# A change to a kernel

A Trainium2 kernel in Tile. Each change is traced through the code before it is run; then its result is given, and at the end why.

## The inputs

From the reference program:

~~~python
D_MODEL = 1024
BATCH = 1
SEQ = 1024
DEPTH = 1
SB_HEADS = 8
SB_HEAD_DIM = 64
MLA_HEADS = 8
QK_NOPE_DIM = 64
QK_ROPE_DIM = 32
V_HEAD_DIM = 64
Q_LORA_RANK = 256
KV_LORA_RANK = 128
SB_WIDTH = SB_HEADS * SB_HEAD_DIM
MLA_WIDTH = MLA_HEADS * V_HEAD_DIM
D_MIX = SB_WIDTH + MLA_WIDTH
IN_COLS = 3 * SB_WIDTH + Q_LORA_RANK + KV_LORA_RANK + QK_ROPE_DIM
D_FF = 2816
CONV_WIDTH = 3
PLE_DIM = 256
Q_BLOCK = 128
ROPE_THETA = 10000.0
NORM_EPS = 1e-6
MAX_POS_OFFSET = 4096
kernel_name = 'hybrid_stickbreak_mla_block'
_drawn_inputs = setup_inputs
def setup_inputs(seed: int = 0) -> dict:
    key = jax.random.key(seed)
    ks = jax.random.split(key, 24)
    f32 = jnp.float32
    def normal(k, shape, scale):
        return jax.random.normal(k, shape, f32) * scale
    def gain(k, shape):
        return 1.0 + 0.05 * jax.random.normal(k, shape, f32)
    L = DEPTH
    x = normal(ks[0], (BATCH, SEQ, D_MODEL), 1.0)
    p = normal(ks[1], (DEPTH, BATCH, SEQ, PLE_DIM), 1.0)
    offsets = jax.random.randint(ks[2], (BATCH, 1), 0, MAX_POS_OFFSET, dtype=jnp.int32)
    positions = offsets + jnp.arange(SEQ, dtype=jnp.int32)[None, :]
    return {
        'x': x,
        'p': p,
        'positions': positions,
        'w_in': normal(ks[3], (L, D_MODEL, IN_COLS), D_MODEL ** -0.5),
        'g_pre_mix': gain(ks[4], (L, D_MODEL)),
        'g_q_lat': gain(ks[5], (L, Q_LORA_RANK)),
        'w_q_up': normal(ks[6], (L, Q_LORA_RANK, MLA_HEADS * (QK_NOPE_DIM + QK_ROPE_DIM)), Q_LORA_RANK ** -0.5),
        'g_kv_lat': gain(ks[7], (L, KV_LORA_RANK)),
        'w_kv_up': normal(ks[8], (L, KV_LORA_RANK, MLA_HEADS * (QK_NOPE_DIM + V_HEAD_DIM)), KV_LORA_RANK ** -0.5),
        'g_grp_sb': gain(ks[9], (L, SB_WIDTH)),
        'g_grp_mla': gain(ks[10], (L, MLA_WIDTH)),
        'w_o': normal(ks[11], (L, D_MIX, D_MODEL), D_MIX ** -0.5),
        'g_post_mix': gain(ks[12], (L, D_MODEL)),
        'g_pre_ffn': gain(ks[13], (L, D_MODEL)),
        'w_up': normal(ks[14], (L, D_MODEL, 2 * D_FF), D_MODEL ** -0.5),
        'conv_w': normal(ks[15], (L, CONV_WIDTH, 2 * D_FF), CONV_WIDTH ** -0.5),
        'conv_b': normal(ks[16], (L, 2 * D_FF), 0.01),
        'w_down': normal(ks[17], (L, D_FF, D_MODEL), D_FF ** -0.5),
        'g_post_ffn': gain(ks[18], (L, D_MODEL)),
        'w_ple': normal(ks[19], (L, PLE_DIM, D_MODEL), PLE_DIM ** -0.5),
        'g_ple_gate': gain(ks[20], (L, D_MODEL)),
        'w_ple_gate': normal(ks[21], (L, D_MODEL, D_MODEL), D_MODEL ** -0.5),
        'b_ple_gate': normal(ks[22], (L, D_MODEL), 0.01),
        'g_post_ple': gain(ks[23], (L, D_MODEL)),
    }
def setup_inputs(seed=0):
    import zlib
    import numpy as np
    out = dict(_drawn_inputs(seed))
    spreads = {}
    factors = {'conv_b': 7.687, 'g_ple_gate': 6.068, 'b_ple_gate': 64.0}
    for name, (base, spread) in spreads.items():
        noise = np.random.default_rng([zlib.crc32(name.encode()), seed]).standard_normal(out[name].shape)
        drawn = base * np.exp(spread * noise) if base else spread * noise
        out[name] = __import__('jax').numpy.asarray(drawn.astype(out[name].dtype))
    for name, factor in factors.items():
        out[name] = (out[name] * factor).astype(out[name].dtype)
    return out
~~~

## The kernel

This version passes the check below. Parts that the changes do not touch are left out, as marked.

~~~python
import math
from contextlib import ExitStack
import concourse.bass as bass
import concourse.tile as tile
from concourse import mybir
from concourse.masks import make_identity
from concourse._compat import with_exitstack
F32 = mybir.dt.float32
F32R = mybir.dt.float32r
I32 = mybir.dt.int32
AF = mybir.ActivationFunctionType
ALU = mybir.AluOpType
AX = mybir.AxisListType
BF16 = mybir.dt.bfloat16
PSUM = bass.MemoryType.PSUM
P = 128
S = 1024
D = 1024
NT = 8
NK = 8
H = 512
HD = 64
DFF = 2816
NCH = DFF // P
EPS = 1e-6
NEG = -1.0e30
QL = 256
KVL = 128
ROPE = 32
LAT = QL + KVL + ROPE
QW = 96
MLA_SCALE = 96.0 ** -0.5
SB_RATE = 0.75
ML_RATE = (1.2, 0.8)
WO_RATE = (0.6, 0.6, 2.5)
AHEAD = 0.9
EMB_RATE = 1.0
LATER = (500, 0, 0, 2000)
NORM_GROUPS = (((0, 1), (2, 3)), ((0, 1, 2, 3),))
NORM_ACT = ((1, 3), ())
@with_exitstack
def tile_hybrid_block(ctx: ExitStack, tc: tile.TileContext, a: dict, out: bass.AP):
    nc = tc.nc
    act, dve, pool, pe, sp = nc.scalar, nc.vector, nc.gpsimd, nc.tensor, nc.sync
    const = ctx.enter_context(tc.tile_pool(name="const", bufs=1))
    stage = ctx.enter_context(tc.tile_pool(name="stage", bufs=1))
    dram = ctx.enter_context(tc.tile_pool(name="dram", bufs=1, space=bass.MemoryType.DRAM))
    o_dram = dram.tile([8, P, S], F32, name="o_dram")
    x1_dram = dram.tile([NT, P, D], F32, name="x1_dram")
    e_dram = dram.tile([NT, P, D], F32, name="e_dram")
    lat_dram = dram.tile([P, NT, LAT], F32, name="lat_dram")
    q_dram = dram.tile([4, P, NT, 2 * QW], F32, name="q_dram")
    k_dram = dram.tile([4, P, S], F32, name="k_dram")
    kr_dram = dram.tile([ROPE, S], F32, name="kr_dram")
    v_dram = dram.tile([P, NT, H], F32, name="v_dram")
    n0_dram = [dram.tile([2, P, H], F32, name=f"n0_dram{j}") for j in range(4)]
    p1_dram, u_dram = ([dram.tile([P, H], F32, name=f"{x}_dram{c}") for c in range(NCH)]
                       for x in ("p1", "u"))
    f_dram = [dram.tile([P, S], F32, name=f"f_dram{c}") for c in range(NCH)]
    ident = const.tile([P, P], F32, name="ident")
    make_identity(nc, ident)
    ident_r = const.tile([P, P], F32R, name="ident_r")
    ones_r = const.tile([P, 2], F32R, name="ones_r")
    mask_sb = const.tile([P, P], F32R, name="mask_sb")
    mask_ml = const.tile([P, P], F32R, name="mask_ml")
    one_f = const.tile([P, 2], F32, name="one_f")
# ... lines 67 to 69 left out
    def load_const(name, shape, dt=F32):
        t = const.tile(shape, dt, name="c_" + name)
        pool.dma_start(t, a[name])
        return t
    uid = [0]
    def nm(s):
        uid[0] += 1
        return f"{s}_{uid[0]}"
    def split(h, l, src, gain=None, on_pool=False):
        if gain is None:
            act.copy(h, src)
            (pool if on_pool else dve).tensor_tensor(l, src, h, ALU.subtract)
        else:
            act.activation(h, src, AF.Copy, scale=gain)
            dve.scalar_tensor_tensor(l, src, gain, h, ALU.mult, ALU.subtract)
    def load_w(src, width=512):
        w = stage.tile([P, 512], F32, tag="ws", name=nm("ws"), bufs=3)
        dst = w[:, :width]
        if len(src.shape) == 3:
            dst = dst.rearrange("p (a b) -> p a b", a=src.shape[1])
        sp.dma_start(dst, src)
        return w
    def split_w(src, width=512, gain=None, on_pool=False, where=None):
        w = load_w(src, width)
        wh = (where or stage).tile([P, 512], F32R, tag="wh", name=nm("wh"), bufs=4)
        wl = (where or stage).tile([P, 512], F32R, tag="wl", name=nm("wl"), bufs=4)
        split(wh[:, :width], wl[:, :width], w[:, :width], gain, on_pool)
        return wh, wl
    def mm3(ps, lh, ll, rh, rl, start, stop):
        pe.matmul(ps, lh, rh, start=start, stop=False)
        pe.matmul(ps, lh, rl, start=False, stop=False)
        pe.matmul(ps, ll, rh, start=False, stop=stop)
    def rstd_dve(small, ssq, count, n, tag, bufs=None):
        m = small.tile([P, n], F32, tag=tag + "m", name=nm(tag), bufs=bufs)
        y = small.tile([P, n], I32, tag=tag + "r", name=nm(tag), bufs=bufs)
        t = small.tile([P, n], F32, tag=tag + "t", name=nm(tag), bufs=bufs)
        dve.tensor_scalar(m, ssq, 1.0 / count, EPS, ALU.mult, ALU.add)
        dve.tensor_scalar(y, m.bitcast(I32), -0.5, float(0x5F3759DF), ALU.mult, ALU.add)
        y = y.bitcast(F32)
        for _ in range(3):
            if n == 1:
                dve.scalar_tensor_tensor(t, y, m, y, ALU.mult, ALU.mult)
            else:
                dve.tensor_tensor(t, y, y, ALU.mult)
                dve.tensor_tensor(t, t, m, ALU.mult)
            dve.tensor_scalar(t, t, -0.5, 1.5, ALU.mult, ALU.add)
            dve.tensor_tensor(y, y, t, ALU.mult)
        return y
    def rotate(eng, p_, x1, x2, cs, sn, shape):
        t = [p_.tile([P] + shape, F32, tag=f"rt{i}", name=nm("rt")) for i in range(2)]
        eng.tensor_tensor(t[0], x1, sn, ALU.mult)
        eng.tensor_tensor(t[1], x2, sn, ALU.mult)
        eng.tensor_tensor(x1, x1, cs, ALU.mult)
        eng.tensor_tensor(x2, x2, cs, ALU.mult)
        eng.tensor_tensor(x1, x1, t[1], ALU.subtract)
        eng.tensor_tensor(x2, x2, t[0], ALU.add)
    cos_t = const.tile([P, NT, 16], F32, name="cos_t")
    sin_t = const.tile([P, NT, 16], F32, name="sin_t")
    class Fill:
        def __init__(self):
            self.gens = []
            self.credit = 0.0
            self.free = True
        def add(self, g, later=0):
            self.gens.append((g, later))
        def one(self):
            g, later = self.gens[0]
            tc.cur_priority += later
            try:
                r = next(g)
                self.free = r is not None
                if r == "wait":
                    self.credit = 0.0
            except StopIteration:
                self.gens.pop(0)
                self.free = True
            tc.cur_priority -= later
        def step(self, amount=1.0):
            self.credit = self.credit + amount if self.gens else 0.0
            while self.credit >= 1.0 and self.gens:
                self.credit -= 1.0
                self.one()
        def settle(self):
            while self.gens and not self.free:
                self.one()
            self.credit = 0.0
        def drain(self):
            while self.gens:
                self.one()
            self.credit = 0.0
    fill = Fill()
    prepare = Fill()
    now = {}
    def bank():
        return now["bank"]()
    def tmp(dt=F32):
        return now["tmp"](dt)
    big_a = ctx.enter_context(tc.tile_pool(name="big_a", bufs=2, reuse_waits="tile"))
    sb_scope = ExitStack()
    scope_b = ExitStack()
    big_b = scope_b.enter_context(tc.tile_pool(name="big_b", bufs=2, reuse_waits="tile"))
    ata = sb_scope.enter_context(tc.tile_pool(name="attn_a", bufs=1, side="right",
                                              reuse_waits="tile"))
    hTh = [p_.tile([P, 4, S], F32R, tag="b", name=nm("hTh")) for p_ in (big_a, big_b)]
    hTl = [p_.tile([P, 4, S], F32R, tag="b", name=nm("hTl")) for p_ in (big_a, big_b)]
    def sb_tiles(c):
        ks = [ata.tile([P, S], F32R, tag=tag, name=nm(tag), bufs=2) for tag in ("ka", "kb")]
        vt = [ata.tile([P, NT, P], F32R, tag="v", name=nm("v"), bufs=3) for _ in range(2)]
        return {"c": c, "k": ks, "v": vt}
    def w_in_block(ci, k4):
        return a["w_in"][ci, :, k4 * 4:k4 * 4 + 4, :]
    def project(ci, consume, ths=(0, 1), ws=None):
        ws = ws or [split_w(w_in_block(ci, k4)) for k4 in range(2)]
        for th in ths:
# ... lines 184 to 195 left out
    def to_q(tiles):
        def consume(th, ps):
            if th == 0:
                tiles["q"] = (tile4("qa", 2), tile4("qb", 2))
                tiles["qz"] = [[high_q[e][(2 * tiles["c"] + g) % 3] for g in range(2)]
                               for e in range(2)]
            sl = slice(th * H, th * H + H)
            for e in range(2):
                q, z = tiles["q"][e], tiles["qz"][e][th]
                split(z[hs[e], :], q[hs[e], sl], ps[hs[e], :])
                act.copy(q[hs[1 - e], sl], ps[hs[e], :])
        return consume
    def to_k(tiles):
        def consume(th, ps):
            sl = slice(th * H, th * H + H)
            for e in range(2):
                k = tiles["k"][e]
                split(k[hs[e], sl], k[hs[1 - e], sl], ps[hs[e], :])
        return consume
    def to_v(tiles):
        def consume(th, ps):
            vr = ata.tile([P, H], F32, tag="vt", name=nm("vt"), bufs=2)
            act.copy(vr, ps)
            p2 = bank()
            for j in range(4):
                pe.transpose(p2[:, j * P:(j + 1) * P], vr[:, j * P:(j + 1) * P], ident)
            pv = p2.rearrange("p (j e d) -> p j e d", j=4, e=2)
            js = slice(th * 4, th * 4 + 4)
            for e in range(2):
                vt = tiles["v"][e]
                split(vt[:, js, 0:HD], vt[:, js, HD:2 * HD], pv[:, :, e, :])
        return consume
    pairs = [sb_tiles(0)]
    with tc.tile_pool(name="pre", bufs=1) as pre, \
            tc.tile_pool(name="prep", bufs=8, space=PSUM, reuse_waits="tile") as prep:
        def pbank(tag, bufs):
            return prep.tile([P, H], F32, tag=tag, name=nm("pm"), bufs=bufs)
        now["bank"] = lambda: pbank("mm", 5)
        xs = []
        def load_x(ts):
            for t in ts:
                xt = pre.tile([P, D], F32, tag="xt", name=nm("xt"), bufs=6)
                sp.dma_start(xt, a["x"][t * P:(t + 1) * P, :])
                xs.append(xt)
        load_x(range(4))
        first = [load_w(w_in_block(4, 0)), load_w(w_in_block(4, 1)), load_w(w_in_block(8, 0))]
        load_x(range(4, 6))
        g_pre_mix = load_const("g_pre_mix", [P, NK])
        posi = pre.tile([P, NT], I32, name="posi")
        pool.dma_start(posi, a["positions"])
        invf = pre.tile([P, 16], F32, name="invf")
# ... lines 247 to 252 left out
        for op_, dst in ((ALU.is_gt, mask_sb), (ALU.is_ge, mask_ml)):
            mf = pre.tile([P, P], F32, name=nm("mf"))
# ... lines 255 to 258 left out
        def normed(th):
            for ts in NORM_GROUPS[th]:
                n = len(ts)
                ssq = pre.tile([P, n], F32, tag=f"ssq{n}", name=nm("ssq"), bufs=2)
                for i, t in enumerate(ts):
                    junk = pre.tile([P, D], BF16, tag="junk", name=nm("junk"), bufs=1)
# ... lines 265 to 280 left out
        def split_of(w):
            wh = stage.tile([P, 512], F32R, tag="wh", name=nm("wh"), bufs=4)
            wl = stage.tile([P, 512], F32R, tag="wl", name=nm("wl"), bufs=4)
            split(wh, wl, w, None, True)
            return wh, wl
        posf = pre.tile([P, NT], F32, name="posf")
        ang = pre.tile([P, NT, 16], F32, name="ang")
        MAGIC = 12582912.0
# ... lines 289 to 297 left out
        def rotary():
# ... lines 299 to 301 left out
            for dst, off in ((sin_t, 0.0), (cos_t, 0.25)):
                kk = pre.tile([P, NT, 16], F32, tag="kk", name=nm("kk"), bufs=1)
                rr = pre.tile([P, NT, 16], F32, tag="rr", name=nm("rr"), bufs=1)
# ... lines 305 to 308 left out
                for c in parts:
                    pr = pre.tile([P, NT, 16], F32, tag="pr", name=nm("pr"), bufs=1)
# ... lines 311 to 317 left out
        wlh = pre.tile([P, NK, LAT], F32R, name="wlh")
        wll = pre.tile([P, NK, LAT], F32R, name="wll")
        lat = pre.tile([P, NT, LAT], F32, name="lat")
        def latents(th):
            ts = slice(th * 4, th * 4 + 4)
            lss = pre.tile([P, 4, 2], F32, tag="lss", name=nm("lss"), bufs=2)
            for j in range(4):
# ... lines 325 to 331 left out
                j2 = pre.tile([P, QL], BF16, tag="j2", name=nm("j2"), bufs=1)
# ... lines 333 to 352 left out
        for _ in project(4, to_k(pairs[0]), (0,), kws):
            pass
        for _ in project(8, to_v(pairs[0]), (0,), vws):
# ... lines 356 to 364 left out
        for _ in project(4, to_k(pairs[0]), (1,), kws):
            pass
        for _ in project(8, to_v(pairs[0]), (1,), vws):
            pass
    atb = sb_scope.enter_context(tc.tile_pool(name="attn_b", bufs=1, side="right",
                                              reuse_waits="tile"))
    def tile4(tag, bufs):
        return atb.tile([P, S], F32R, tag=tag, name=nm(tag), bufs=bufs)
    def pieces(n):
        return [(0, n)] if n <= H else [(0, n // 2), (n // 2, n)]
    def masked(dst, mask):
        pe.matmul(dst[:, -P:], ident_r, mask, start=False, stop=True)
    def weighted_sum(u, p_, ptr, pav, rate):
        g, w, v = u["g"], u["w"], u["v"]
        av = pav.tile([P, H], F32, tag="av", name=nm("av"))
        last = 4 * g + 3
        def transposed(j):
            tr = one_bank(ptr, "tr")
            for i in range(max(4 * g, j), last + 1):
                c = (i - 4 * g) * P
                pe.transpose(tr[:, c:c + P], w[i][:, j * P:(j + 1) * P], ident)
            return tr
        nxt = transposed(0)
        for j in range(last + 1):
            lo = max(0, j - 4 * g) * P
            tr = nxt
            th = p_.tile([P, H], F32R, tag="th", name=nm("th"), bufs=2)
            tl = p_.tile([P, H], F32R, tag="tl", name=nm("tl"), bufs=2)
# ... lines 393 to 400 left out
        t_ = p_.tile([HD, H], F32, tag="tl", name=nm("tmp"), bufs=2)
# ... lines 402 to 413 left out
        def start(u):
            u["pre"](u)
            return softmax(u)
        for _ in start(units[0]):
# ... lines 418 to 431 left out
    def psum(name, bufs, side="left"):
        cm = tc.tile_pool(name=name, bufs=bufs, space=PSUM, side=side, reuse_waits="tile")
        return cm, cm.__enter__()
    def one_bank(pool_, tag):
        return pool_.tile([P, H], F32, tag=tag, name=nm(tag))
    def cycle(makers):
        n = [0]
        def make():
            n[0] += 1
            return makers[(n[0] - 1) % len(makers)]()
        return make
    ptr = ctx.enter_context(tc.tile_pool(name="ptr", bufs=2, space=PSUM, reuse_waits="tile"))
    pav = ctx.enter_context(tc.tile_pool(name="pav", bufs=1, space=PSUM, reuse_waits="tile"))
    ppj = ctx.enter_context(tc.tile_pool(name="ppj", bufs=1, space=PSUM, reuse_waits="tile"))
    x_cm, px = psum("px", 2)
    y_cm, py = psum("py", 2, "right")
    now["bank"] = cycle([lambda: one_bank(ppj, "pj")] + [lambda: one_bank(px, "pj")] * 2)
    now["tmp"] = lambda dt: atb.tile([P, H], dt, tag="lt", name=nm("lt"), bufs=4)
    def latent_t(j, th, lh, ll):
        src = tmp().rearrange("p (t c) -> p t c", t=4)
        sp.dma_start(src, lat_dram[:, th * 4:th * 4 + 4, j * P:(j + 1) * P])
        ps = bank()
        for t in range(4):
            pe.transpose(ps[:, t * P:(t + 1) * P], src[:, t], ident)
        split(lh, ll, ps)
    def mla_prepare(kv_only):
        if kv_only:
# ... lines 459 to 465 left out
            zs = big_a.tile([P, 4, H], F32R, tag="b", name="lkv")
# ... lines 467 to 497 left out
        for th in range(2):
# ... lines 499 to 503 left out
        for th in range(2):
            ls = lq[th]
            for t in range(4):
                qt = atb.tile([P, 8, QW], F32, tag="qt", name=nm("qt"), bufs=2)
                qf = qt.rearrange("p a b -> p (a b)")
                for i in range(2):
                    ps = bank()
                    for k in range(2):
                        lh = ls[k][:, t * P:(t + 1) * P]
                        ll = ls[k][:, H + t * P:H + (t + 1) * P]
                        mm3(ps[:, :384], lh, ll, wq[i][k][0][:, :384],
                            wq[i][k][1][:, :384], k == 0, k == 1)
                    act.copy(qf[:, i * 384:(i + 1) * 384], ps[:, :384])
                    yield
                tt = th * 4 + t
# ... lines 519 to 523 left out
    high_q = [[atb.tile([P, H], F32R, name=f"qz{e}{i}") for i in range(3)] for e in range(2)]
# ... lines 525 to 528 left out
        for _ in z:
            pass
    kcs = []
    for i in range(2):
        kc = atb.tile([P, S + 1], F32, tag="kc", name=f"kc{i}", bufs=2)
# ... lines 534 to 536 left out
    def sb_softmax(u):
        g, w = u["g"], u["w"]
        z = u["tiles"]
        q, qz, k = z["q"][u["e"]], z["qz"][u["e"]][g], z["k"][u["e"]]
        for i in range(4 * g, 4 * g + 4):
# ... lines 542 to 546 left out
            for c0, c1 in pieces(n):
                sc = one_bank(py, "sc")[:, :c1 - c0]
                pe.matmul(sc, qz[:, zs], k[:, c0:c1], start=True, stop=False)
                pe.matmul(sc, q[:, qs], k[:, c0:c1], start=False, stop=c1 < n)
                if c1 == n:
# ... lines 552 to 557 left out
            dve.tensor_tensor(w[i], w[i], kc[:, S - n + 1:S + 1], ALU.mult)
            fill.step(SB_RATE)
            yield
    units = []
    def sb_pre(u):
        c, g, e = u["c"], u["g"], u["e"]
        if e == 0 and g == 0:
            fill.drain()
            sb_pre.o = atb.tile([P, S], F32, tag="o", name=nm("o"), bufs=1)
            if c < 3:
                z = sb_tiles(c + 1)
                pairs.append(z)
                for ci, f_ in ((c + 5, to_k), (c + 9, to_v), (c + 1, to_q)):
                    fill.add(project(ci, f_(z)), LATER[0])
            else:
                fill.add(mla_prepare(True), LATER[0])
        u["tiles"] = pairs[c]
        u["v"] = lambda j: pairs[c]["v"][e][:, j, :]
        u["out"] = sb_pre.o
        u["o"] = sb_pre.o[hs[e], g * H:(g + 1) * H]
        u["w"] = {i: atb.tile([P, (i + 1) * P], F32, tag=f"w{i}", name=nm(f"w{i}"))
                  for i in range(4 * g, 4 * g + 4)}
    for c in range(4):
        for e in range(2):
            for g in range(2):
                units.append({"c": c, "e": e, "g": g, "pre": sb_pre})
        units[-1]["post"] = lambda u: pool.dma_start(o_dram[u["c"]], u["out"])
    run_units(units, sb_softmax, atb, ptr, pav, (SB_RATE, SB_RATE))
    fill.drain()
    scope_b.close()
    x_cm.__exit__(None, None, None)
    mq_cm = tc.tile_pool(name="mla_q", bufs=1, reuse_waits="tile")
    mq = mq_cm.__enter__()
    x_cm, px = psum("px2", 1)
    now["bank"] = lambda: one_bank(ppj, "pj")
    sb_scope.close()
    shared = tc.tile_pool(name="shared", bufs=1, side="right", reuse_waits="tile")
    sh = shared.__enter__()
    def gain_row(name):
        t = sh.tile([P, D], F32, tag="gb", name=nm(name), bufs=2)
        sp.dma_start(t, a[name].to_broadcast([P, D]))
        return t
    def halves(p_):
        return [p_.tile([P, NK, H], F32R, tag="b", name=nm("bh")) for _ in range(2)]
    def group_ssq(src, sq, s, ps):
        act.activation(sq, src, AF.Square)
        dve.tensor_reduce(s[0], sq.rearrange("p c t -> p t c"), AX.X, ALU.add)
        split(s[1], s[2], s[0])
        pe.matmul(ps[:, :2], s[1], ones_r, start=True, stop=False)
        pe.matmul(ps[:, :2], s[2], ones_r, start=False, stop=True)
    def o_tile(c0, t):
        src = tmp().rearrange("p (c t) -> p c t", c=4)
        sp.dma_start(src, o_dram[c0:c0 + 4, :, t * P:(t + 1) * P].rearrange("c p t -> p c t"))
        return src
    def group_rstd(c0, ts):
        n = len(ts)
        ssm = sh.tile([P, n], F32, tag=f"ssm{n}", name=nm("ssm"))
        for j, t in enumerate(ts):
            src = o_tile(c0, t)
            sq = tmp().rearrange("p (c t) -> p c t", c=4)
            s_ = [sh.tile([P, P], dt, tag=f"s{i}", name=nm("s"))
                  for i, dt in enumerate((F32, F32R, F32R))]
            ps = bank()
            group_ssq(src, sq, s_, ps)
            dve.tensor_copy(ssm[:, j:j + 1], ps[:, 0:1])
            yield True
        return rstd_dve(sh, ssm, 512, n, f"rg{n}")
    def group_product(c0, ts, consume):
        for dh in range(2):
            ds_ = slice(dh * 512, dh * 512 + 512)
            wo = [split_w(a["w_o"][(c0 + c) * P:(c0 + c + 1) * P, ds_], 512,
                          g_grp[:, c0 + c:c0 + c + 1], where=now.get("wo")) for c in range(4)]
            yield True
            for j, t in enumerate(ts):
                src = o_tile(c0, t)
                oh = tmp(F32R).rearrange("p (c t) -> p c t", c=4)
                ol = tmp(F32R).rearrange("p (c t) -> p c t", c=4)
                act.copy(oh, src)
                pool.tensor_tensor(ol, src, oh, ALU.subtract)
                yield True
                ps = bank()
                for c in range(4):
                    pe.matmul(ps, oh[:, c], wo[c][0], start=c == 0, stop=False)
                    pe.matmul(ps, oh[:, c], wo[c][1], start=False, stop=False)
                yield
                for c in range(4):
                    pe.matmul(ps, ol[:, c], wo[c][0], start=False, stop=c == 3)
                consume(j, t, ds_, dh, ps)
                yield True
    def out_proj_sb(th, rows):
        ts = range(th * 4, th * 4 + 4)
        rsb = yield from group_rstd(0, ts)
        def consume(j, t, ds_, dh, ps):
            act.activation(rows[j][:, ds_], ps, AF.Copy, scale=rsb[:, j:j + 1])
        yield from group_product(0, ts, consume)
    def out_proj_mla(th, rows, h2):
        ts = range(th * 4, th * 4 + 4)
        rm = yield from group_rstd(4, ts)
        def consume(j, t, ds_, dh, ps):
            r = rows[j][:, ds_]
            dve.scalar_tensor_tensor(r, ps, rm[:, j:j + 1], r, ALU.mult, ALU.add)
        yield from group_product(4, ts, consume)
        hd_ = (slice(0, H), slice(H, D))
        def rstd_rows():
            ssq = sh.tile([P, 4], F32, tag="ssq", name=nm("ssq"), bufs=2)
            for j in range(4):
                junk = tmp().bitcast(BF16)
                act.activation(junk, rows[j], AF.Square, accum_out=ssq[:, j:j + 1])
            return rstd_dve(sh, ssq, D, 4, "rn", 2)
        r = rstd_rows()
        for j, t in enumerate(ts):
            dve.scalar_tensor_tensor(rows[j], rows[j], r[:, j:j + 1], g_post_mix, ALU.mult,
                                     ALU.mult)
            for h_ in hd_:
                xt = tmp()
                sp.dma_start(xt, a["x"][t * P:(t + 1) * P, h_])
                pool.tensor_tensor(rows[j][:, h_], rows[j][:, h_], xt, ALU.add)
            pool.dma_start(x1_dram[t], rows[j])
            yield "chain"
        r = rstd_rows()
        for j in range(4):
            for k4, h_ in enumerate(hd_):
                n = tmp()
                dve.scalar_tensor_tensor(n, rows[j][:, h_], r[:, j:j + 1], g_pre_ffn[:, h_],
                                         ALU.mult, ALU.mult)
                ps = bank() if th == 0 else one_bank(ptr, "tr")
                for k in range(4):
                    pe.transpose(ps[:, k * P:(k + 1) * P], n[:, k * P:(k + 1) * P], ident)
                if th == 0:
                    raw = tmp()
                    act.copy(raw, ps)
                    pool.dma_start(n0_dram[j][k4], raw)
                    d = [z[:, k4 * 4:k4 * 4 + 4, j * P:(j + 1) * P] for z in h2]
                    split(d[0], d[1], ps.rearrange("p (k t) -> p k t", k=4))
                    yield "chain"
                elif k4 == 0:
                    ps0 = ps
                else:
                    yield from combined(j, ps0, ps, h2)
    def combined(j, b12, b22, ts_):
        def out(i, src, on_pool=False):
            d = [z[:, :, j * P:(j + 1) * P] for z in ts_[i]]
            split(d[0], d[1], src.rearrange("p (k t) -> p k t", k=4), None, on_pool)
        def raw(k4):
            t = tmp()
            sp.dma_start(t, n0_dram[j][k4])
            return t
        b11 = raw(0)
        t1 = tmp()
        dve.tensor_tensor(t1, b12, b11, ALU.subtract)
        s22 = tmp()
        act.copy(s22, b22)
        t2 = tmp()
        pool.tensor_tensor(t2, s22, t1, ALU.subtract)
        t3 = tmp()
        dve.tensor_tensor(t3, s22, b12, ALU.subtract)
        out("t1", t1, True)
        yield "chain"
        out("t3", t3)
        b21 = raw(1)
        t4 = tmp()
        pool.tensor_tensor(t4, b21, t2, ALU.subtract)
        out("t2", t2)
        out("b22", b22)
        yield "chain"
        out("t4", t4, True)
        yield "chain"
    def embed(th, z):
        wple = [[split_w(a["w_ple"][k * P:(k + 1) * P, i * 512:(i + 1) * 512])
                 for k in range(2)] for i in range(2)]
        pt = []
        for i in range(2):
            t0 = th * H + i * 256
            pt.append(tmp().rearrange("p (t d) -> p t d", t=2))
            sp.dma_start(pt[i], a["p"][t0:t0 + 256, :].rearrange("(t p) d -> p t d", p=P))
        for j in range(2):
            ps = bank()
# ... lines 735 to 737 left out
            split(z[2 * j], z[2 * j + 1], ps)
        yield True
        for t in range(4):
            tk = slice(t * P, t * P + P)
            for i in range(2):
                ps = bank()
                for k in range(2):
                    mm3(ps, z[2 * k][:, tk], z[2 * k + 1][:, tk], wple[i][k][0],
                        wple[i][k][1], k == 0, k == 1)
                es = tmp()
                act.copy(es, ps)
                pool.dma_start(e_dram[th * 4 + t, :, i * 512:(i + 1) * 512], es)
                yield True
    def embed_early():
        z = big_a.tile([P, 4, H], F32R, tag="b", name="pe")
        yield from embed(0, [z[:, i] for i in range(4)])
    def embed_late():
        yield from embed(1, [sh.tile([P, H], F32R, tag=x, name=nm("pe"), bufs=b)
                             for x, b in (("uf", 3),) * 3 + (("t2", 6),)])
    def by_turns(a_, b_, rate):
        credit = 0.0
        for r in a_:
            credit += rate if r == "chain" else 0.0
            yield r
            while credit >= 1.0:
                credit -= 1.0
                yield next(b_, True)
        yield from b_
    def up_block(v, c, k4):
        return a["w_up"][v * NCH + c, :, k4 * 4:k4 * 4 + 4, :]
    def up_product(ps, w, b, start):
        for k in range(4):
            ks = slice(k * P, k * P + P)
            pe.matmul(ps, w[0][:, ks], b[0][:, k], start=start and k == 0, stop=False,
                      skip_group_check=not start)
            pe.matmul(ps, w[0][:, ks], b[1][:, k], start=False, stop=False,
                      skip_group_check=not start)
        yield
        for k in range(4):
            ks = slice(k * P, k * P + P)
            pe.matmul(ps, w[1][:, ks], b[0][:, k], start=False, stop=k == 3,
                      skip_group_check=not start)
    def up_sums(raw, s):
        a21, a22, a11 = (raw(1, 0), raw(1, 1), raw(0, 0))
        pool.tensor_tensor(s[0], a21, a22, ALU.add)
        pool.tensor_tensor(s[1], s[0], a11, ALU.subtract)
        pool.tensor_tensor(s[2], a11, a21, ALU.subtract)
        return (s[1], False), (s[0], False), (s[2], True), (a22, True)
    def up_sum_4(raw, s1, dst):
        pool.tensor_tensor(dst, raw(0, 1), s1, ALU.subtract)
        return ((dst, True),)
    def first_up_sums():
        s = [now["wo"].tile([P, 512], F32, tag="wh", name=nm("s"), bufs=4) for _ in range(3)]
        raw = lambda v, k4: load_w(up_block(v, 0, k4))
        some = up_sums(raw, s)
        def splits(slots):
            last = sh.tile([P, H], F32, tag="uf", name=nm("uf"), bufs=3)
            res = []
            for src, on_pool in some + up_sum_4(raw, s[1], last):
                w = [stage.tile([P, 512], F32R, tag=x, name=nm(x), bufs=4)
                     for x in ("wh", "wl")] if len(res) < 4 else [z[:, 0] for z in slots]
                split(w[0], w[1], src, None, on_pool)
                res.append(w)
            return res
        return splits
    def up_first(h2):
        todo = [(c, k4) for c in range(NCH) for k4 in range(2)]
        ready = []
        for c in range(NCH):
            ps = now["up"]()
            for k4 in range(2):
                while len(ready) < 3 and todo:
                    ready.append(split_w(up_block(0, todo[0][0], todo.pop(0)[1])))
                b = [z[:, k4 * 4:k4 * 4 + 4] for z in h2]
                yield from up_product(ps, ready.pop(0), b, k4 == 0)
                t = sh.tile([P, H], F32, tag="uf", name=nm("uf"), bufs=3)
                act.copy(t, ps)
                pool.dma_start((p1_dram, u_dram)[k4][c], t)
                yield True if k4 else None
            if c == NCH - 4:
                now["splits"] = first_up_sums()
    with tc.tile_pool(name="mla", bufs=1, side="right", reuse_waits="tile") as ml:
        now["up"] = bank
        now["tmp"] = lambda dt: sh.tile([P, H], dt, tag="t2", name=nm("t2"), bufs=6)
        kts = [[(mq if i < 2 else ml).tile([P, S], F32R, name=nm("kt")) for _ in range(2)]
               for i in range(3)]
        turn = {}
        def mt(tag, shape, dt, bufs):
            i = turn.get(tag, 0)
            turn[tag] = (i + 1) % bufs
            p_ = mq if i < (2 if tag == "ld" else 1) else ml
            return p_.tile(shape, dt, tag=f"{tag}{i}", name=nm(tag))
# ... lines 830 to 832 left out
        def load_q(pr):
            g, c = pr // 4, pr % 4
            t = mt("qld", [P, 4, 2 * QW], F32, 2)
            sp.dma_start(t, q_dram[c, :, 4 * g:4 * g + 4, :])
            loads["q", pr] = t
        def load_k(pr):
            g, c = pr // 4, pr % 4
            n = (g + 1) * H
            for e in range(2):
                t = mt("ld", [P, S], F32, 3)
                sp.dma_start(t[:HD, :n], k_dram[c, e * HD:(e + 1) * HD, :n])
                if 2 * pr + e - 8 * g < 3:
                    sp.dma_start(t[HD:QW, :n], kr_dram[:, :n])
                loads["k", 2 * pr + e] = t
        def load_v(pr):
            g, c = pr // 4, pr % 4
            n = 4 * g + 4
            t = mt("ld", [P, NT, P], F32, 3)
            sp.dma_start(t[:, :n], v_dram[:, :n, c * P:(c + 1) * P])
            loads["v", pr] = t
        def make_k(n):
            t = loads.pop(("k", n))
            g = n // 8
            rows = QW if n - 8 * g < 3 else HD
            w = (g + 1) * H
            h, l = kts[n % 3]
            act.copy(h[:rows, :w], t[:rows, :w])
            yield
            pool.tensor_tensor(l[:rows, :w], t[:rows, :w], h[:rows, :w], ALU.subtract)
            yield
        def make_v(n):
            t = loads["v", n // 2]
            e, j = n % 2, 4 * (n // 8) + 4
            z = ml.tile([P, NT, P], F32R, tag="v", name=nm("v"), bufs=3)
            src = t[:, :j, e * HD:(e + 1) * HD]
            act.copy(z[:, :j, :HD], src)
            pool.tensor_tensor(z[:, :j, HD:], src, z[:, :j, :HD], ALU.subtract)
            vs_[n] = z
            yield
        def make_q(n):
            t = loads["q", n // 2]
            e = n % 2
            h, l = [mt("q" + x, [P, H], F32R, 2) for x in "hl"]
            ps = ptr.tile([P, H], F32, tag="tr", name=nm("tr"))
            for i in range(4):
                pe.transpose(ps[:QW, i * P:(i + 1) * P], t[:, i, e * QW:(e + 1) * QW], ident)
            act.activation(h[:QW], ps[:QW, :], AF.Copy, scale=MLA_SCALE)
            dve.scalar_tensor_tensor(l[:QW], ps[:QW, :], MLA_SCALE, h[:QW], ALU.mult,
                                     ALU.subtract)
            qs_[n] = (h, l)
            yield
        def ml_pre(u):
# ... lines 885 to 887 left out
            if e == 0:
                ml_pre.o = ml.tile([P, H], F32, tag="o", name=nm("o"), bufs=2)
# ... lines 890 to 901 left out
            u["k"], u["q"] = kts[n % 3], qs_[n]
            u["v"] = lambda j: vs_[n][:, j, :]
            u["out"] = ml_pre.o
            u["o"] = ml_pre.o[hs[e], :]
            g = u["g"]
            first = n == 0
            u["w"] = {i: (mq if first else ml).tile([P, (i + 1) * P], F32, tag=f"w{i % 4}",
                                                    name=nm(f"w{i}"), bufs=1 if first else 2)
                      for i in range(4 * g, 4 * g + 4)}
            if n == 8:
# ... lines 912 to 915 left out
        whole = lambda p_: p_.tile([P, 2, H], F32, tag="sc2", name=nm("sc"))
        part = lambda: one_bank(py, "sc").rearrange("p (a b) -> p a b", a=1)
        score = (cycle([part, part, lambda: whole(px)]),
                 cycle([lambda: whole(px), lambda: whole(py_[0])]))
        def ml_softmax(u):
            g, w = u["g"], u["w"]
            (qh, ql), (kh, kl) = u["q"], u["k"]
            sm = stage.tile([P, 4], F32, tag="sm", name=nm("sm"), bufs=2)
            for i in range(4 * g, 4 * g + 4):
# ... lines 925 to 928 left out
                for m, (c0, c1) in enumerate(ps):
                    dst = sc[:, m, :c1 - c0]
                    pe.matmul(dst, qh[:QW, qs], kh[:QW, c0:c1], start=True, stop=False)
                    pe.matmul(dst, qh[:QW, qs], kl[:QW, c0:c1], start=False, stop=False)
                    pe.matmul(dst, ql[:QW, qs], kh[:QW, c0:c1], start=False, stop=c1 < n)
# ... lines 934 to 937 left out
                mx = stage.tile([P, 1], F32, tag="mx", name=nm("mx"), bufs=4)
                dve.tensor_reduce(mx, al, AX.XY, ALU.max, negate=True)
                act.activation(w[i].rearrange("p (a b) -> p a b", a=np_), al, AF.Exp, bias=mx,
                               accum_out=sm[:, i % 4:i % 4 + 1])
                prepare.step()
                fill.step(ML_RATE[g])
                yield
            rs = stage.tile([P, 4], F32, tag="rs", name=nm("rs"), bufs=2)
            dve.reciprocal(rs, sm)
            u["rs"] = [stage.tile([P, 4], F32R, tag="rs" + x, name=nm("rs"), bufs=2) for x in "hl"]
            dve.tensor_copy(u["rs"][0], rs)
            dve.tensor_tensor(u["rs"][1], rs, u["rs"][0], ALU.subtract)
        h2 = []
        def ml_post(u):
            if u["e"] == 1:
                g = u["g"]
                pool.dma_start(o_dram[4 + u["c"] // 2, :, g * H:(g + 1) * H], u["out"])
            if u["n"] == 7:
                h2.append(halves(big_a))
                fill.add(by_turns(out_proj_mla(0, rows0, h2[0]),
                                  embed_late(), EMB_RATE), LATER[2])
                fill.add(up_first(h2[0]), LATER[3])
        load_k(0)
        load_q(0)
# ... lines 962 to 967 left out
        rows0 = [sh.tile([P, D], F32, tag="s4", name=nm("row"), bufs=4) for _ in range(4)]
        fill.add(out_proj_sb(0, rows0), LATER[1])
        fill.add(embed_early(), LATER[1])
        units = [{"n": n, "c": n % 8, "e": n % 2, "g": n // 8, "pre": ml_pre, "post": ml_post}
                 for n in range(16)]
        run_units(units, ml_softmax, ml, ptr, pav, ML_RATE)
        fill.settle()
    mq_cm.__exit__(None, None, None)
    x_cm.__exit__(None, None, None)
    y_cm[0].__exit__(None, None, None)
    px = ctx.enter_context(tc.tile_pool(name="px3", bufs=2, space=PSUM, reuse_waits="tile"))
    py = ctx.enter_context(tc.tile_pool(name="py3", bufs=2, space=PSUM, side="right",
                                        reuse_waits="tile"))
    now["bank"] = cycle([lambda: one_bank(py, "mm"), lambda: one_bank(pav, "av"),
                         lambda: one_bank(ppj, "pj")])
    now["up"] = cycle([lambda: one_bank(px, "mm"), lambda: one_bank(px, "mm"),
                       lambda: one_bank(py, "mm")])
    tp_cm = tc.tile_pool(name="tp", bufs=1, reuse_waits="tile")
    tp = tp_cm.__enter__()
    tb = {i: [tp.tile([P, 4, H], F32R, name=i + x) for x in "hl"]
          for i in ("t1", "t2", "t3", "t4", "b22")}
    with tc.tile_pool(name="wo", bufs=1, side="right", reuse_waits="tile") as wo_:
        now["wo"] = wo_
        rows1 = [sh.tile([P, D], F32, tag="s4", name=nm("row"), bufs=4) for _ in range(4)]
        for _ in out_proj_sb(1, rows1):
            fill.step(WO_RATE[0])
        for r in out_proj_mla(1, rows1, tb):
            fill.step(WO_RATE[1 + (r == "chain")])
        fill.drain()
        slots = [big_a.tile([P, NK, H], F32R, tag="b", name=nm("ws")) for _ in range(2)]
        ready = now["splits"](slots)
    now["bank"] = cycle([lambda: one_bank(px, "mm"), lambda: one_bank(py, "mm"),
                         lambda: one_bank(pav, "av"), lambda: one_bank(px, "mm"),
                         lambda: one_bank(py, "mm"), lambda: one_bank(ppj, "pj")])
    shared.__exit__(None, None, None)
    with tc.tile_pool(name="up", bufs=1, side="right", reuse_waits="tile") as up:
        turn = [1]
        def up_split(src, on_pool):
            i = turn[0] % NK
            turn[0] += 1
            w = [z[:, i] for z in slots]
            split(w[0], w[1], src, None, on_pool)
            return w
        def up_tile(tag, n, bufs):
            return up.tile([P, n], F32, tag=tag, name=nm(tag), bufs=bufs)
        def up_weights():
            for c in range(1, NCH):
                def raw(v, k4):
                    t = up_tile("wr", 512, 6)
                    sp.dma_start(t.rearrange("p (a b) -> p a b", a=4), up_block(v, c, k4))
                    return t
                s = [up_tile("s", 512, 4) for _ in range(4)]
                for src, on_pool in up_sums(raw, s) + up_sum_4(raw, s[1], s[3]):
                    yield up_split(src, on_pool)
        def conv(v, c, u):
            y = up_tile(f"y{v}", S, 2)
            ci = v * NCH + c
            act.activation(y, u, AF.Identity, bias=conv_b[:, ci:ci + 1], scale=conv_w[:, ci, 2:3])
            for d in (1, 2):
                dve.scalar_tensor_tensor(y[:, d:], u[:, :S - d], conv_w[:, ci, 2 - d:3 - d],
                                         y[:, d:], ALU.mult, ALU.add)
            return y
        weights = up_weights()
        ready.append(next(weights))
        for c in range(NCH):
            p1 = up_tile("p1", H, 2)
            sp.dma_start(p1, p1_dram[c])
            u = [up_tile(f"u{v}", S, 2) for v in range(2)]
            sp.dma_start(u[0][:, :H], u_dram[c])
            py_, pz_ = bank(), bank()
            q = [up_tile(f"q{i}", H, 2) for i in range(2)]
            def times(ps, b, start=False):
                for _ in up_product(ps, ready.pop(0), tb[b], start):
                    pass
                ready.extend(w for w in [next(weights, None)] if w)
            times(py_, "t2", True)
            dve.tensor_tensor(q[0], p1, py_, ALU.add)
            times(pz_, "t1", True)
            times(py_, "t3")
            dve.tensor_tensor(q[1], p1, py_, ALU.add)
            dve.tensor_tensor(u[1][:, H:], q[1], pz_, ALU.add)
            times(py_, "t4")
            dve.tensor_tensor(u[1][:, :H], p1, py_, ALU.add)
            times(pz_, "b22")
            dve.tensor_tensor(u[0][:, H:], q[0], pz_, ALU.add)
            y = [conv(v, c, u[v]) for v in range(2)]
# ... lines 1054 to 1057 left out
    big_c = ctx.enter_context(tc.tile_pool(name="big_c", bufs=2, reuse_waits="tile"))
    rp = ctx.enter_context(tc.tile_pool(name="rows", bufs=1, reuse_waits="tile"))
    def bcast(name):
        t = rg.tile([P, D], F32, tag="gb", name=nm(name), bufs=3)
        sp.dma_start(t, a[name].to_broadcast([P, D]))
        return t
    def row_tile(s="row"):
        return rp.tile([P, D], F32, tag="row", name=nm(s), bufs=4)
    def xl_tile(src, n=D):
        t = rp.tile([P, n], F32, tag="xl", name=nm("xl"), bufs=4)
        sp.dma_start(t, src)
        return t
    def row_rstd(src):
        ssq = rp.tile([P, 1], F32, tag="ssq", name=nm("ssq"), bufs=4)
        junk = rp.tile([P, D], BF16, tag="junk", name=nm("junk"), bufs=1)
        act.activation(junk, src, AF.Square, accum_out=ssq)
        return rstd_dve(rp, ssq, D, 1, "rn", 4)
    def norm_transposed(row, t, dst):
        r = row_rstd(row)
        xs_ = rp.tile([P, D], F32, tag="xs", name=nm("xs"), bufs=2)
        dve.tensor_scalar(xs_, row, r, None, ALU.mult)
        for k4 in range(2):
            ps = one_bank(ptr, "tr")
            for k in range(4):
                kk = k4 * 4 + k
                pe.transpose(ps[:, k * P:(k + 1) * P], xs_[:, kk * P:(kk + 1) * P], ident)
            d = [z[:, k4 * 4:k4 * 4 + 4, t * P:(t + 1) * P] for z in dst]
            split(d[0], d[1], ps.rearrange("p (k t) -> p k t", k=4))
    def residual(row, xt, gain, dst):
        r = row_rstd(row)
        dve.scalar_tensor_tensor(row, row, r, gain, ALU.mult, ALU.mult)
        dve.tensor_tensor(row, row, xt, ALU.add)
        pool.dma_start(dst, row)
    below = tc.tile_pool(name="below", bufs=1, side="right", reuse_waits="tile")
    below.__enter__().tile([P, 11 * S + H], F32, name="below")
    fpool = tc.tile_pool(name="fp", bufs=1, side="right", reuse_waits="tile")
    fp = fpool.__enter__()
    rg = ctx.enter_context(tc.tile_pool(name="gains", bufs=1, reuse_waits="tile"))
    late = {}
    def ffn_down(th):
        rows = [row_tile("fd") for _ in range(4)]
        for dh in range(2):
            ds_ = slice(dh * 512, dh * 512 + 512)
            banks = [bank() for _ in range(4)]
            for c in range(NCH):
                wh, wl = split_w(a["w_down"][c * P:(c + 1) * P, ds_])
                fh = fp.tile([P, H], F32R, tag="fh", name=nm("fh"), bufs=2)
                fl = fp.tile([P, H], F32R, tag="fl", name=nm("fl"), bufs=2)
                fr = fp.tile([P, H], F32, tag="fr", name=nm("fr"), bufs=4)
                sp.dma_start(fr, f_dram[c][:, th * H:th * H + H])
                split(fh, fl, fr)
                for t in range(4):
                    tk = slice(t * P, t * P + P)
                    mm3(banks[t], fh[:, tk], fl[:, tk], wh, wl, c == 0, c == NCH - 1)
                fill.step(0.4)
            for t in range(4):
                if t % 2:
                    act.copy(rows[t][:, ds_], banks[t])
                else:
                    dve.tensor_copy(rows[t][:, ds_], banks[t])
# ... lines 1118 to 1120 left out
        def finish():
            for t in range(4):
                xt = xl_tile(x1_dram[th * 4 + t])
                residual(rows[t], xt, late["g"], x1_dram[th * 4 + t])
                yield
                norm_transposed(rows[t], t, nt)
                yield
# ... lines 1128 to 1134 left out
    gp = ctx.enter_context(tc.tile_pool(name="gp", bufs=1, side="right", reuse_waits="tile"))
    wg = {}
    def gate_weights():
        for dh in range(2):
            for k in range(NK):
# ... lines 1140 to 1142 left out
                else:
                    w = stage.tile([P, 512], F32, tag="ws", name=nm("ws"), bufs=3)
                    sp.dma_start(w, src)
                    wh = gp.tile([P, 512], F32R, tag=f"gh{dh}{k}", name=nm("gh"))
                    wl = gp.tile([P, 512], F32R, tag=f"gl{dh}{k}", name=nm("gl"))
# ... lines 1148 to 1151 left out
    for t in range(NT):
# ... lines 1153 to 1158 left out
        ssq = rp.tile([P, 4], F32, tag="sqs", name=nm("sqs"), bufs=2)
        for n, (c0, c1) in enumerate(zip(cuts, cuts[1:])):
# ... lines 1161 to 1174 left out
            junk = rp.tile([P, H], BF16, tag="jnk", name=nm("junk"), bufs=1)
# ... lines 1176 to 1186 left out
def kernel(**inputs):
# ... lines 1188 to 1191 left out
    def cols(w, n):
        k = w.shape[0] // P
        return np.ascontiguousarray(w.reshape(k, P, n, P).transpose(2, 1, 0, 3))
    def per_part(v):
        return np.ascontiguousarray(v.reshape(-1, P).T)
# ... lines 1197 to 1230 left out
    for name, v in arrays.items():
        v = np.ascontiguousarray(v)
        feed["in_" + name] = v
        aps[name] = nc.dram_tensor("in_" + name, v.shape, mybir.dt.from_np(v.dtype),
                                   kind="ExternalInput").ap()
    out = nc.dram_tensor("out_0_dram", (S, D), F32, kind="ExternalOutput").ap()
# ... lines 1237 to 1241 left out
~~~

## The check

Each version is built for the chip and then run in the instruction-level simulator with its race detector on. The run must end, and the outputs must be finite and agree with the reference within bounds. A version can fail by a data race, a semaphore race, a deadlock, NaN or inf, wrong values, a read of memory that it has not written, or a refusal by the build. The simulator fills memory that was never written with NaN and refuses most reads of bytes that still belong to an earlier tile. Tile gives a tile its slot at its first write; tiles of one tag take their slots in the order in which the code first writes them, while other ready work may be reordered; a deadlock over slots is found when the kernel is built. The race detector takes semaphore waits and drains, with what follows from them, as order. Queue order serves between TensorE's matmuls and transposes, except in the row-tile case below; on another engine it does not order a compute instruction's write after an earlier compute instruction's read, whatever the distance. It also counts as data races, when nothing orders them, two engines on one PSUM bank and 32-partition quadrant, reads included; two matmuls from different row tiles of one tiling mode into one bank and quadrant; and two Pool instructions in which different Q7 cores both read or both write the same 16 partitions, the cores being counted from each operand's start partition. A wait on an engine's compute instruction covers its earlier compute instructions. Most reads of SBUF or PSUM bytes last written under another tensor's name are refused, padding included.

## Change 1, to the kernel above

~~~diff
--- before.py
+++ after.py
@@ -32,7 +32,7 @@
 MLA_SCALE = 96.0 ** -0.5
 SB_RATE = 0.75
 ML_RATE = (1.2, 0.8)
-WO_RATE = (0.6, 0.6, 2.5)
+WO_RATE = (0.5, 2.0)
 AHEAD = 0.9
 EMB_RATE = 1.0
 LATER = (500, 0, 0, 2000)
@@ -53,7 +53,6 @@
     k_dram = dram.tile([4, P, S], F32, name="k_dram")
     kr_dram = dram.tile([ROPE, S], F32, name="kr_dram")
     v_dram = dram.tile([P, NT, H], F32, name="v_dram")
-    n0_dram = [dram.tile([2, P, H], F32, name=f"n0_dram{j}") for j in range(4)]
     p1_dram, u_dram = ([dram.tile([P, H], F32, name=f"{x}_dram{c}") for c in range(NCH)]
                        for x in ("p1", "u"))
     f_dram = [dram.tile([P, S], F32, name=f"f_dram{c}") for c in range(NCH)]
@@ -620,7 +619,7 @@
             ps = bank()
             group_ssq(src, sq, s_, ps)
             dve.tensor_copy(ssm[:, j:j + 1], ps[:, 0:1])
-            yield True
+            yield "chain"
         return rstd_dve(sh, ssm, 512, n, f"rg{n}")
     def group_product(c0, ts, consume):
         for dh in range(2):
@@ -684,23 +683,21 @@
                 for k in range(4):
                     pe.transpose(ps[:, k * P:(k + 1) * P], n[:, k * P:(k + 1) * P], ident)
                 if th == 0:
-                    raw = tmp()
-                    act.copy(raw, ps)
-                    pool.dma_start(n0_dram[j][k4], raw)
                     d = [z[:, k4 * 4:k4 * 4 + 4, j * P:(j + 1) * P] for z in h2]
                     split(d[0], d[1], ps.rearrange("p (k t) -> p k t", k=4))
                     yield "chain"
                 elif k4 == 0:
                     ps0 = ps
                 else:
-                    yield from combined(j, ps0, ps, h2)
-    def combined(j, b12, b22, ts_):
+                    yield from combined(j, ps0, ps, *h2)
+    def combined(j, b12, b22, first, ts_):
         def out(i, src, on_pool=False):
             d = [z[:, :, j * P:(j + 1) * P] for z in ts_[i]]
             split(d[0], d[1], src.rearrange("p (k t) -> p k t", k=4), None, on_pool)
         def raw(k4):
             t = tmp()
-            sp.dma_start(t, n0_dram[j][k4])
+            d = [z[:, k4 * 4:k4 * 4 + 4, j * P:(j + 1) * P] for z in first]
+            pool.tensor_tensor(t.rearrange("p (k t) -> p k t", k=4), d[0], d[1], ALU.add)
             return t
         b11 = raw(0)
         t1 = tmp()
@@ -787,7 +784,7 @@
         pool.tensor_tensor(dst, raw(0, 1), s1, ALU.subtract)
         return ((dst, True),)
     def first_up_sums():
-        s = [now["wo"].tile([P, 512], F32, tag="wh", name=nm("s"), bufs=4) for _ in range(3)]
+        s = [now["wo"].tile([P, 512], F32, tag="wl", name=nm("s"), bufs=4) for _ in range(3)]
         raw = lambda v, k4: load_w(up_block(v, 0, k4))
         some = up_sums(raw, s)
         def splits(slots):
@@ -989,10 +986,10 @@
     with tc.tile_pool(name="wo", bufs=1, side="right", reuse_waits="tile") as wo_:
         now["wo"] = wo_
         rows1 = [sh.tile([P, D], F32, tag="s4", name=nm("row"), bufs=4) for _ in range(4)]
-        for _ in out_proj_sb(1, rows1):
-            fill.step(WO_RATE[0])
-        for r in out_proj_mla(1, rows1, tb):
-            fill.step(WO_RATE[1 + (r == "chain")])
+        for r in out_proj_sb(1, rows1):
+            fill.step(WO_RATE[r == "chain"])
+        for r in out_proj_mla(1, rows1, (h2[0], tb)):
+            fill.step(WO_RATE[r == "chain"])
         fill.drain()
         slots = [big_a.tile([P, NK, H], F32R, tag="b", name=nm("ws")) for _ in range(2)]
         ready = now["splits"](slots)
~~~

### Trace

1. The diff, in order.
 - `WO_RATE` goes from three entries to two.
 - `n0_dram` (four DRAM tiles `[2, P, H]`) is removed.
 - `group_rstd` yields `"chain"` in place of `True`.
 - `out_proj_mla`, th 0: the `raw` copy and its DMA store are removed (one `t2` tile of `sh` fewer per k4).
 - `combined` takes `first`. `raw(k4)` becomes a Pool add of the high and low parts into a `t2` tile.
 - `first_up_sums`: three F32 tiles of the `wo` pool move from tag `wh` to `wl`, both with bufs=4.
 - The driver of th 1 passes `(h2[0], tb)` and picks its rate by `r == "chain"`.

2. `WO_RATE`. Its readers are the two loops of the th 1 driver, and both use `WO_RATE[r == "chain"]`, index 0 or 1. No printed line uses index 2. `r` may be None, True or "chain", and the comparison is a bool in each case. This closes at once.

3. `n0_dram`. Its only printed writer was `pool.dma_start(n0_dram[j][k4], raw)` and its only printed reader was `raw(k4)` in `combined`. Both are gone, and the waits that went with them were those of that DRAM pair.

4. The new `raw`. For k4=0, j=0 it reads `z[:, 0:4, 0:128]` of both tiles of `h2[0]`. These come from `halves(big_a)`, shape `[P, NK=8, H=512]`, 16 KiB per partition each. Who writes the bytes? `split(d[0], d[1], ...)` at th 0 writes the same slices for every j in 0..3 and k4 in 0..1, so all 8 blocks are covered. The operands are SBUF, and Pool may read and write SBUF. The destination is `t` seen as `[P, 4, 128]`, the same element count. The sum h + l restores the fp32 value closely, because l is the remainder after rounding to F32R. Nothing here produces a gross value error.

5. Lifetime of `h2[0]`. The next `big_a` tiles of tag `b` are `slots`, created after `fill.drain()` and first written in `now["splits"](slots)`. All `combined` reads come earlier in the code, and releases cover all accessors. The longer life does not cross a later writer that the reads depend on.

6. Call shape. At th 1, `h2` inside `out_proj_mla` is `(h2[0], tb)`, and `combined(j, ps0, ps, *h2)` binds first=`h2[0]`, ts_=`tb`. At th 0 the argument is the plain list `h2[0]`, and `for z in h2` still walks two tiles. This closes.

7. `group_rstd` now yields `"chain"` four times, at j=0..3. Who listens? The th 1 driver does, and so does `by_turns(out_proj_mla(0, rows0, h2[0]), embed_late(), EMB_RATE)`, with `EMB_RATE = 1.0`. Its line is `credit += rate if r == "chain" else 0.0`, then `yield next(b_, True)` while credit is at least 1.
 - Before the change, the first chain of `out_proj_mla(0)` came from the row loop after `yield from group_product(4, ts, consume)`. `embed_late` therefore began only after both dh passes.
 - After the change, the order is: rstd j=0, embed step 1; j=1, embed step 2; j=2, embed step 3; j=3, embed step 4; then `group_product`, which yields only True or None and gives embed no credit. Embed step 5 comes after the first row-loop chain.

8. What does embed hold over that gap? Step 1 makes `wple = [[split_w(...) for k in range(2)] for i in range(2)]` with no `where`. That is four `stage` tiles of tag `wh` and four of tag `wl`, each tag with bufs=4, so both tags are full. Steps 2 to 4 do (t=0, i=0), (t=0, i=1) and (t=1, i=0). The readers left are (t=1, i=1) and t=2, 3 for both i. All four (i, k) pairs are read again by `mm3(ps, ..., wple[i][k][0], wple[i][k][1], ...)` in steps 5 to 9. No `wple` tile can be released before those.

9. What does `group_product(4, ...)` ask for? `split_w(..., where=now.get("wo"))` for c=0..3. Is `now["wo"]` set by then? It is assigned only in `with tc.tile_pool(name="wo", ...)`, after the whole MLA pass.
 Does this fill step run before that? The step wanted is the ninth of `by_turns`. Ahead of it in the queue are `out_proj_sb(0)` with 4 + 2·13 = 30 yields plus its end, and `embed_early` with 9 plus its end: 41 calls. The printed `fill.step(ML_RATE[g])` in `ml_softmax` alone gives 32·1.2 = 38.4 in the first eight units and 32·0.8 = 25.6 in the last eight, about 64 against 41 + 9 = 50. None of these generators yields "wait". The code of `run_units` and `weighted_sum` is partly left out and can only add steps, judging by the rate argument they take. So `now.get("wo")` is None and the weights go to `stage`, tags `wh` and `wl`, bufs=4: the same slots as `wple`.

10. Can the scheduler get out by running embed steps 5 to 9 first? The `group_product` weight `wh` of c=0 is the fifth tile of the tag after the four `wple` tiles, and it waits for a `wple` release. That needs the matmuls of embed step 5 and later. Those write `ps = bank()`. In this phase `now["bank"]` is `one_bank(ppj, "pj")`, a pool with bufs=1, and tiles of one tag are first written in code order. The `pj` tiles of `group_product` (8 of them: dh 0..1, j 0..3) stand before embed step 5's. The first is written by `pe.matmul(ps, oh[:, c], wo[c][0], ...)`, which needs the blocked weights.
 The cycle is: `wo` weight → release of `wple` → embed step 5 matmul → its `pj` tile → `group_product` `pj` tile → `wo` weight. Priority cannot break it, since slot order within a tag is fixed. Tag `t2` of `sh` (bufs=6) adds a second knot, because the `oh` and `ol` tiles ahead of `es` are held by the same blocked matmuls.

11. Was the same cycle absent in the passing version? There the `group_product` weights precede `wple` in both tags and their last readers precede embed's `pj` tiles, so every wait pointed backwards in the code. The change reverses exactly that.

12. The `wl` tag of `first_up_sums`. Three `s` tiles stay live until `splits`, and `group_product` at th 1 wants four `wl`. This is safe only if `c == NCH - 4` = 18 comes after the last dh weights of th 1. The tag swap from `wh` to `wl` keeps the count (three of four) and the size (2 KiB). Where c=18 falls depends on step counts partly left out (`run_units`, `weighted_sum`), so this stays a possible second cycle, not needed for the verdict.

13. Weighing. The values and the new Pool reads hold up. The change to `"chain"` in `group_rstd` starts `embed_late` before `group_product(4)` in `by_turns`, and four held weight pairs then fill the stage tags that the product needs. The cycle passes only through data dependencies, slot releases and fixed tag orders, so it is present on every schedule and would be met while slots are allotted, before anything runs. The forecast is a deadlock over slots found by the build.

Verdict before the run: it deadlocks (chance of passing: 4 in 100).

### Result

The version deadlocked.

~~~text
DeadlockException: Deadlock detected!
Tile wh_1391_5736 (needed by I-5738, InstActivation from kernel.py::82) is waiting for a slot of tag 'wh' of pool 'stage' (bufs=4); all of that tag's slots are held by wh_1320_5490, wh_1323_5496, wh_1326_5502, wh_1329_5508.
Tile ws_1399_5752 (needed by I-5753, InstDMACopy from kernel.py::89) is waiting for a slot of tag 'ws' of pool 'stage' (bufs=3); all of that tag's slots are held by ws_1390_5734, ws_1393_5740, ws_1396_5746.
Tile t2_1452_5922 (needed by I-5924, InstTensorCopy from kernel.py::634) is waiting for a slot of tag 't2' of pool 'shared' (bufs=6); all of that tag's slots are held by pe_1318_5487, t2_1420_5795, t2_1421_5796, t2_1440_5872, t2_1441_5873, t2_1451_5920.
If the tiles on a line above must be live at the same time, raise bufs= for their tag or give some of them another tag.
  line 1234, in kernel: with tile.TileContext(nc, schedule_with_timeline_sim=True) as tc:
~~~

## Trying a fix

Steps 7 to 10 found it: `wh_1320`, `wh_1323`, `wh_1326`, `wh_1329` are `wple`'s highs, `wh_1391` the first weight of `group_product(4, ...)`, `pe_1318` a latent of `embed_late`. The chain in `group_rstd` must not reach `by_turns`; only the second half's driver needs it.

~~~diff
--- before.py
+++ after.py
@@ -620,5 +620,5 @@
             group_ssq(src, sq, s_, ps)
             dve.tensor_copy(ssm[:, j:j + 1], ps[:, 0:1])
-            yield "chain"
+            yield "chain" if ts[0] else True
         return rstd_dve(sh, ssm, 512, n, f"rg{n}")
     def group_product(c0, ts, consume):
~~~

At th 0 `ts[0]` is 0, so `embed_late` starts after both weight passes again; th 1 keeps its chains. The risk is step 12's `wl` hold: the last th 1 weights now come after about 21 + 8 + 6.5 = 35.5 fill steps against 28.2 before, and `first_up_sums` must come later. Assuming left-out loops step once per block, it is likely near 50, so a pass is favoured. Chance of passing: 83 in 100.

The patched version passed the check.

The patched version passed, not run on a chip. It cures the fault: `by_turns` gets no early credit, and th 1 keeps its higher rate. It gives up only the "chain" of `group_rstd` at th 0, where the yield is `True` as before the change, so `embed_late` waits again. "a latent of `embed_late`" is false: `pe_1318` is part of `a["p"]`, split into `z[3]`. "near 50" guessed at left-out loops; the run shows no second deadlock, not that count.

## Why change 1 failed

The deciding rule comes from the check's description: tiles of one tag are first written in code order, and a deadlock over slots is found when the kernel is built. Before the change `True` gave `by_turns` no credit, so embed began after both dh passes, and its `wple` tiles stood behind the weights of `group_product` in both tags.

On a chip. The build stops while the instructions are being ordered, so no program exists and nothing reaches a chip.

The trace in hindsight. Steps 7 to 10 decided it, and the message shows the `wh` wait and the `t2` knot; the `pj` link of the cycle is not named in it.

The sum in step 9, "about 64 against 41 + 9 = 50", is right for the printed steps alone but is not enough by itself. `by_turns` is added only at `u["n"] == 7`, and `step` discards credit while no generator is queued, so unseen steps that finish the 41 calls early would lose their surplus. If the post of unit 7 runs before unit 8 steps, the printed steps give 38 calls of the 41 by then, and the last eight units add 25.6 against 3 + 9 = 12; if unseen steps finish the 41 earlier, it is 25.6 against 9. When that post runs is decided in the left-out `run_units`. The message confirms the conclusion: `wh_1391` waits in pool `stage`, so `now["wo"]` was not yet set.

Step 12's second cycle did not show: the patched version keeps `first_up_sums()` at `c == NCH - 4` and tag `wl`, and it passed.

To carry over. When a generator's yield value is changed to pace one driver, look for every other driver that tests the value. Then recount which tiles of a shared tag are already held when the interleaved generator starts earlier.
